# A change to a kernel

A Trainium2 kernel in Tile for eight cores. Each change is traced through the code before it is run; then its result is given, and at the end why.

## The inputs

From the reference program:

~~~python
D_MODEL = 2048
BATCH = 1
SEQ = 256
DEPTH = 2
HEAD_DIM = 128
N_ATTN_HEADS = D_MODEL // (2 * HEAD_DIM)
N_CONV_GROUPS = D_MODEL // (2 * HEAD_DIM)
D_ATTN = N_ATTN_HEADS * HEAD_DIM
D_CONV = N_CONV_GROUPS * HEAD_DIM
D_MIX = D_ATTN + D_CONV
D_IN = 3 * D_ATTN + 3 * D_CONV
SPLIT_POINTS = (D_ATTN, 2 * D_ATTN, 3 * D_ATTN, 3 * D_ATTN + D_CONV, 3 * D_ATTN + 2 * D_CONV)
D_FF = 4 * D_MODEL
CONV_WIDTH = 3
DILATED_CONFIGS = ((128, 1), (512, 4), (2048, 16))
BAND_BLOCK = 128
ROPE_THETA = 10000.0
DEEPNORM_ALPHA = (2 * DEPTH) ** 0.25
DEEPNORM_BETA = (8 * DEPTH) ** -0.25
MOD_SCALE = 0.1
LN_EPS = 1e-5
RMS_EPS = 1e-6
NEG_INF = -1e30
kernel_name = "hymba_dilated_attn_shortconv_deepnorm_adaln"
_drawn_inputs = setup_float32
def setup_float32(seed: int = 0) -> dict:
    key = jax.random.key(0)
    ks = jax.random.split(key, 16)
    f32 = jnp.float32
    col_scale = jnp.ones((D_IN,), f32).at[2 * D_ATTN:3 * D_ATTN].set(DEEPNORM_BETA)
    return {
        "x": jax.random.normal(ks[0], (BATCH, SEQ, D_MODEL), f32),
        "c": jax.random.normal(ks[1], (BATCH, D_MODEL), f32),
        "w_in": jax.random.normal(ks[2], (DEPTH, D_MODEL, D_IN), f32) * (D_MODEL ** -0.5) * col_scale,
        "conv_w": jax.random.normal(ks[3], (DEPTH, CONV_WIDTH, D_CONV), f32) * (CONV_WIDTH ** -0.5),
        "mix_norm_g": 1.0 + 0.02 * jax.random.normal(ks[4], (DEPTH, D_MIX), f32),
        "w_out": jax.random.normal(ks[5], (DEPTH, D_MIX, D_MODEL), f32) * (D_MIX ** -0.5) * DEEPNORM_BETA,
        "w_mod": jax.random.normal(ks[6], (DEPTH, D_MODEL, 6 * D_MODEL), f32) * (D_MODEL ** -0.5) * MOD_SCALE,
        "b_mod": 0.01 * jax.random.normal(ks[7], (DEPTH, 6 * D_MODEL), f32),
        "ln1_g": 1.0 + 0.02 * jax.random.normal(ks[8], (DEPTH, D_MODEL), f32),
        "ln1_b": 0.01 * jax.random.normal(ks[9], (DEPTH, D_MODEL), f32),
        "w_ff1": jax.random.normal(ks[10], (DEPTH, D_MODEL, D_FF), f32) * (D_MODEL ** -0.5) * DEEPNORM_BETA,
        "w_ff2": jax.random.normal(ks[11], (DEPTH, D_FF, D_MODEL), f32) * (D_FF ** -0.5) * DEEPNORM_BETA,
        "ln2_g": 1.0 + 0.02 * jax.random.normal(ks[12], (DEPTH, D_MODEL), f32),
        "ln2_b": 0.01 * jax.random.normal(ks[13], (DEPTH, D_MODEL), f32),
    }
def setup_float32(seed=0):
    import zlib
    import numpy as np
    out = dict(_drawn_inputs(seed))
    spreads = {}
    factors = {'mix_norm_g': 5.493, 'ln1_b': 3.199, 'ln2_b': 3.284}
    for name, (base, spread) in spreads.items():
        noise = np.random.default_rng([zlib.crc32(name.encode()), seed]).standard_normal(out[name].shape)
        drawn = base * np.exp(spread * noise) if base else spread * noise
        out[name] = __import__('jax').numpy.asarray(drawn.astype(out[name].dtype))
    for name, factor in factors.items():
        out[name] = (out[name] * factor).astype(out[name].dtype)
    return out
def setup_inputs():
    return {k: jnp.asarray(v).astype(jnp.bfloat16) for k, v in setup_float32(0).items()}
~~~

## The kernel

This version passes the check below.

~~~python
import math
import numpy as np
import concourse.bass as bass
from concourse import mybir
BF = mybir.dt.bfloat16
F32 = mybir.dt.float32
ALU = mybir.AluOpType
ACTF = mybir.ActivationFunctionType
ALL8 = ("core_a", "core_b", "hbm")
GROUPS = [list(range(8))]
D = 2048
S = 256
T = 128
L = 2
HD = 128
ALPHA = float((2 * L) ** 0.25)
LN_EPS = 1e-5
RMS_EPS = 1e-6
SCALE = HD ** -0.5
NEG = -1e30
NSLOT = 12
MAXOUT = 4
PW = 2 * (T + 2) + 4
def input_shard_spec():
    return {
        "x": (None, None, ALL8),
        "w_in": (None, None, "core_a"),
        "mix_norm_g": (None, ALL8),
        "w_out": (None, None, ALL8),
        "ln1_g": (None, ALL8),
        "ln1_b": (None, ALL8),
        "w_ff1": (None, None, ALL8),
        "w_ff2": (None, ALL8, None),
    }
def _tables():
    inv = (10000.0 ** (-np.arange(0, HD, 2, dtype=np.float32) / HD)).astype(np.float32)
    ang = np.arange(S, dtype=np.float32)[:, None] * inv[None, :]
    cos = np.concatenate([np.cos(ang), np.cos(ang)], -1).T
    sin = np.concatenate([np.sin(ang), np.sin(ang)], -1).T
    q = np.arange(S)[:, None]
    k = np.arange(S)[None, :]
    d = q - k
    m = ((d >= 0) & (d <= 128)).astype(np.int32)
    m = m + ((d >= 0) & (d % 4 == 0)) + ((d >= 0) & (d % 16 == 0))
    bm = np.where(m > 0, np.log(np.maximum(m, 1)) / SCALE, NEG)
    f = np.concatenate([cos, sin, bm[:128, :128], bm[128:, :]], axis=1)
    ident = np.eye(128)
    rot = np.zeros((128, 128))
    for j in range(64):
        rot[j + 64, j] = -1.0
        rot[j, j + 64] = 1.0
    bm_t = np.concatenate([ident, rot], axis=1)
    sel = np.zeros((8, 128, 4))
    for r in range(8):
        a = 1.0 if r < 4 else 0.0
        e = math.sqrt(RMS_EPS)
        sel[r] = [a, 1 - a, a * e, (1 - a) * e]
    return f.astype(np.float32), bm_t.astype(np.float32), sel.astype(np.float32)
def kernel(tc, ins, outs):
    import ml_dtypes
    nc = tc.nc
    out = outs[0]
    pid = nc.partition_id()
    f_np, b_np, sel_np = _tables()
    f_dram = nc.inline_tensor(f_np, name="tab_f")
    b_dram = nc.inline_tensor(b_np.astype(ml_dtypes.bfloat16), name="tab_b")
    sel_dram = nc.inline_tensor(sel_np.reshape(8 * 128, 4), name="tab_sel")
    ET = mybir.EngineType
    with (
        tc.sbuf_pool(name="const", bufs=1) as const,
        tc.sbuf_pool(name="wp", bufs=NSLOT) as wp,
        tc.sbuf_pool(name="comm", bufs=1) as comm,
        tc.sbuf_pool(name="work", bufs=2) as work,
        tc.sbuf_pool(name="half", bufs=1) as half,
        tc.psum_pool(name="pacc", bufs=3) as pacc,
        tc.psum_pool(name="patt", bufs=4) as patt,
        tc.psum_pool(name="pst", bufs=1) as pst,
        tc.manual_schedule(engines={ET.PE, ET.DVE, ET.Activation, ET.Pool, ET.SP}),
    ):
        st1 = const.tile([20, 256], BF, name="st1")
        st2 = const.tile([16, 256], BF, name="st2")
        tb = const.tile([128, 256], BF, name="tb")
        xt = const.tile([128, 2, 256], BF, name="xt")
        selt = const.tile([128, 4], F32, name="selt")
        gb = const.tile([2, D], BF, name="gb")
        tf = const.tile([128, 896], F32, name="tf")
        nc.sync.dma_start(out=st1[0:8, :], in_=ins["c"][0, :].rearrange("(k c) -> k c", k=8))
        nc.scalar.dma_start(out=tb[:], in_=b_dram[:, :])
        bview = ins["b_mod"][:, :].flatten().rearrange("(v r c) -> v r c", v=12, r=8)
        nc.scalar.dma_start(out=st1[8:20, :].unsqueeze(1), in_=bview[:, bass.ds(pid, 1), :])
        nc.scalar.dma_start(out=xt[:], in_=ins["x"][0].rearrange("(h p) d -> p h d", p=128))
        nc.scalar.preload_act_table_set("natural_log_exp_and_others")
        for i, n in enumerate(("ln1_g", "ln1_b")):
            nc.gpsimd.dma_start(out=st2[2 * i : 2 * i + 2, :], in_=ins[n][:, :])
        for i, n in enumerate(("ln2_g", "ln2_b")):
            nc.gpsimd.dma_start(out=st2[4 + 2 * i : 6 + 2 * i, :], in_=ins[n][:, bass.ds(pid * 256, 256)])
        nc.gpsimd.dma_start(out=st2[8:10, :], in_=ins["mix_norm_g"][:, :])
        cview = ins["conv_w"][:, :, :].rearrange("l w (j c) -> (l w) j c", j=4)
        nc.gpsimd.dma_start(out=st2[10:16, :].unsqueeze(1), in_=cview[:, bass.ds(pid % 4, 1), :])
        nc.gpsimd.dma_start(out=selt[:], in_=sel_dram[bass.ds(pid * 128, 128), :])
        ident = tb[:, 0:128]
        rotm = tb[:, 128:256]
        cos = tf[:, 0:256]
        sin = tf[:, 256:512]
        bm = [tf[:, 512:640], tf[:, 640:896]]
        am, cm, esc, ebi = (selt[:, i : i + 1] for i in range(4))
        ones = const.tile([128, 128], BF, name="ones")
        nc.vector.memset(ones[:], 1.0)
        sgn = const.tile([128, 2], BF, name="sgn")
        nc.vector.memset(sgn[:, 0:1], -1.0 / D)
        nc.vector.memset(sgn[:, 1:2], 1.0 / D)
        epst = const.tile([128, 1], F32, name="epst")
        nc.vector.memset(epst[:], LN_EPS)
        identf = const.tile([128, 128], F32, name="identf")
        nc.vector.tensor_copy(identf[:], ident)
        prm1 = const.tile([128, 2, 20], F32, name="prm1")
        prm2 = const.tile([128, 2, 16], F32, name="prm2")
        def params(stage, prm, n):
            pt0 = pst.tile([128, 2, n], BF, name="st")
            for t in range(2):
                nc.tensor.transpose(pt0[:, t, :], stage[:, t * 128 : (t + 1) * 128], ident[0:n, 0:n])
            nc.vector.tensor_copy(prm[:], pt0[:])
        params(st1, prm1, 20)
        ex = const.tile([128, 2, 8], F32, name="ex")
        nc.scalar.activation(ex[:], prm1[:, :, 0:8], ACTF.Exp, scale=-1.0)
        nc.vector.tensor_scalar(ex[:], ex[:], 1.0, None, op0=ALU.add)
        nc.vector.reciprocal(ex[:], ex[:])
        cond = const.tile([128, 8, 2], BF, name="cond")
        nc.vector.tensor_tensor(
            cond[:].rearrange("p k t -> p t k"), ex[:], prm1[:, :, 0:8], op=ALU.mult
        )
        def lnp(i, l):
            return prm2[:, :, 2 * i + l]
        ubuf, vbuf, mbuf, rbuf = {}, {}, {}, {}
        for h in range(2):
            ubuf[h] = comm.tile([128, 8, PW], BF, name="uall%d" % h)
            mbuf[h] = comm.tile([128, 8, 2 * T], BF, name="mall%d" % h)
            rbuf[h] = comm.tile([128, 8, 2 * T], BF, name="rall%d" % h)
            vbuf[h] = comm.tile([128, 8, PW], BF, name="vall%d" % h)
        shared = [b[:] for b in (*ubuf.values(), *vbuf.values(), *mbuf.values(), *rbuf.values())]
        chain = []
        sync_dep = mybir.DependencyInfo(mybir.DependencyClass.Sync, mybir.DependencyReason.DATA)
        def stream(dst, src):
            d = nc.sync.dma_start(out=dst, in_=src)
            if len(chain) >= MAXOUT:
                tc.add_manual_dep(d.ins, chain[-MAXOUT].ins.name, sync_dep, reason="pace")
            chain.append(d)
        def load(src, k, parts=4):
            w = wp.tile([128, 4096], BF, name="w")
            wv = w[:].rearrange("p (k c) -> p k c", k=k)
            for a in range(0, k, k // parts):
                stream(wv[:, a : a + k // parts], src[:, a : a + k // parts])
            return wv
        def load_mod(l, v):
            src = ins["w_mod"][l].rearrange("(k p) (v c) -> p k v c", p=128, v=6)
            return load(src[:, :, v, bass.ds(pid * 256, 256)], 16)
        def load_in(l, s):
            src = ins["w_in"][l].rearrange("(k p) (s c) -> p k s c", p=128, s=3)
            return load(src[:, :, s, bass.ds((pid % 4) * 256, 256)], 16)
        def load_out(l):
            return load(ins["w_out"][l].rearrange("(k p) c -> p k c", p=128), 16)
        def load_ff1(l, j):
            src = ins["w_ff1"][l].rearrange("(k p) c -> p k c", p=128)
            return load(src[:, :, j * 256 : (j + 1) * 256], 16)
        def load_ff2(l, j):
            src = ins["w_ff2"][l].rearrange("(k p) c -> p k c", p=128)
            return load(src[:, :, j * 512 : (j + 1) * 512], 8)
        modt = const.tile([128, L, 6, 2], F32, name="modt")
        def mod_vec(l, v, wv):
            pm = pst.tile([128, 2], F32, name="st")
            for t in range(2):
                for k in range(16):
                    nc.tensor.matmul(
                        pm[:, t : t + 1],
                        wv[:, k, t * 128 : (t + 1) * 128],
                        cond[:, k // 2, k % 2 : k % 2 + 1],
                        start=k == 0,
                        stop=k == 15,
                    )
            m = modt[:, l, v, :]
            b = prm1[:, :, 8 + l * 6 + v]
            if v in (1, 2, 4, 5):
                nc.vector.scalar_tensor_tensor(m, pm[:], 1.0, b, op0=ALU.add, op1=ALU.add)
            else:
                nc.vector.tensor_tensor(m, pm[:], b, op=ALU.add)
        fold = const.tile([128, L, 2, 4, 2], F32, name="fold")
        def fold_vec(l, which, sc, sh):
            g, b = lnp(2 * which, l), lnp(2 * which + 1, l)
            f = fold[:, l, which]
            nc.vector.tensor_tensor(f[:, 0, :], g, sc, op=ALU.mult)
            nc.vector.tensor_tensor(f[:, 1, :], b, sc, op=ALU.mult)
            nc.vector.tensor_tensor(f[:, 1, :], f[:, 1, :], sh, op=ALU.add)
            nc.vector.tensor_scalar(f[:, 2, :], g, ALPHA, None, op0=ALU.mult)
            nc.vector.tensor_scalar(f[:, 3, :], b, ALPHA, None, op0=ALU.mult)
        xres = [const.tile([128, 2, T], F32, name="xres%d" % h) for h in range(2)]
        kT = const.tile([128, 2, S], BF, name="kT")
        vT = const.tile([128, 2, 2, T], BF, name="vT")
        pc = const.tile([128, 2, 2 + S], BF, name="pc")
        nc.vector.memset(pc[:], 0.0)
        wd = const.tile([128, L, 3, 2, 128], BF, name="wd")
        hT = [const.tile([128, 8, T], BF, name="hT%d" % h) for h in range(2)]
        abr = const.tile([2, 4, 256], BF, name="abr")
        def conv_diag(l):
            for i in range(3):
                for g in range(2):
                    nc.scalar.activation(
                        wd[:, l, i, g], ident, ACTF.Identity,
                        scale=prm2[:, g, 10 + 3 * l + i : 11 + 3 * l + i],
                    )
        with tc.collective(replica_groups=GROUPS, shared_outs=shared, sems=20) as cc:
            sems = iter(cc.sems)
            def allgather(dst, src):
                r = next(sems)
                inc = cc.remote_dma_broadcast_einops(
                    dst[:].bitcast(F32), src[:].bitcast(F32), remote_sem=r, repeat="R p f -> S p R f"
                )
                cc.wait_inc(r, inc, acquire=[dst[:]])
            def alltoall(dst, src):
                r = next(sems)
                inc = cc.remote_dma_broadcast_einops(
                    dst[:], src[:], remote_sem=r, rearrange="R p S f -> S p R f"
                )
                cc.wait_inc(r, inc, acquire=[dst[:]])
            def moving(buf, k, n):
                o = (k % 2) * (T + 2)
                return buf[:, k // 2, o : o + n]
            def proj_mm(ps, w, buf, g, n, more):
                for k in range(16):
                    nc.tensor.matmul(
                        ps[:, g, 0:n],
                        w[:, k, g * 128 : (g + 1) * 128],
                        moving(buf, k, n),
                        start=k == 0 and (g == 0 or not more),
                        stop=k == 15 and not more,
                    )
            def ab_rows(ps, s):
                abb = work.tile([128, 2, 2], BF, name="abb")
                nc.vector.tensor_copy(abb[:], ps[:, :, T : T + 2])
                pt = pst.tile([2, 2, 128], BF, name="st")
                for g in range(2):
                    nc.tensor.transpose(pt[:, g, :], abb[:, g, :], ident)
                nc.scalar.activation(
                    abr[:, s, :], pt[:].rearrange("p g c -> p (g c)"), ACTF.Identity
                )
            def rank2(ps, s, rows):
                for g in range(2):
                    nc.tensor.matmul(
                        ps[:, g, 0:T],
                        abr[:, s, g * 128 : (g + 1) * 128],
                        rows[:],
                        start=False,
                        stop=g == 1,
                    )
            def rank2_apart(ps, s, rows):
                pc2 = patt.tile([128, 2, T], F32, name="att")
                for g in range(2):
                    nc.tensor.matmul(
                        pc2[:, g], abr[:, s, g * 128 : (g + 1) * 128], rows[:], start=True, stop=True
                    )
                cr = work.tile([128, 2, T], F32, name="cr")
                nc.scalar.activation(cr[:], pc2[:], ACTF.Identity)
                t1 = work.tile([128, 2, T], F32, name="t1")
                nc.vector.tensor_tensor(t1[:], ps[:, :, 0:T], cr[:], op=ALU.add)
                return t1
            def ln_send(ps, gate, f, h, dst, extra=True):
                us = half.tile([128, PW], BF, name="us%d" % h)
                uv = us[:, 0 : 2 * T + 4].rearrange("p (t c) -> p t c", t=2)
                if extra:
                    nc.vector.tensor_copy(uv[:, :, T:], f[:, 0:2, :].rearrange("p i t -> p t i"))
                else:
                    nc.vector.memset(uv[:, :, T:], 0.0)
                z = half.tile([128, 2, T], F32, name="z%d" % h)
                zb = half.tile([128, 2, T], BF, name="zb%d" % h)
                zq = half.tile([128, 2, T], BF, name="zq%d" % h)
                for t in range(2):
                    nc.vector.scalar_tensor_tensor(
                        z[:, t, :], ps[:, t, :], gate[:, t : t + 1], xres[h][:, t, :],
                        op0=ALU.mult, op1=ALU.add,
                    )
                    nc.scalar.activation(zb[:, t], z[:, t], ACTF.Identity)
                    nc.scalar.activation(zq[:, t], z[:, t], ACTF.Square)
                for t in range(2):
                    nc.vector.tensor_scalar(
                        uv[:, t, 0:T], z[:, t, :], f[:, 0, t : t + 1], None, op0=ALU.mult
                    )
                return us, z, zb, zq
            def ln_stats(st, dst):
                us, z, zb, zq = st
                pz = pst.tile([128, 2], F32, name="st")
                for i, a in enumerate((zb, zq)):
                    for t in range(2):
                        nc.tensor.matmul(
                            pz[:, i : i + 1], a[:, t, :], sgn[:, i : i + 1], start=t == 0, stop=t == 1
                        )
                nc.vector.tensor_copy(us[:, 2 * T + 4 :].bitcast(F32), pz[:])
                allgather(dst, us)
                return z
            def ln_recv(dst, key):
                s2 = work.tile([128, 2], F32, name="s2")
                nc.vector.tensor_reduce(
                    out=s2[:],
                    in_=dst[:, :, 2 * T + 4 :].bitcast(F32).rearrange("p r i -> p i r"),
                    axis=mybir.AxisListType.X,
                    op=ALU.add,
                )
                var = work.tile([128, 2], F32, name="var")
                nc.vector.scalar_tensor_tensor(
                    var[:, 0:1], s2[:, 0:1], s2[:, 0:1], s2[:, 1:2], op0=ALU.mult, op1=ALU.subtract
                )
                nc.vector.tensor_scalar(var[:, 0:1], var[:, 0:1], -1.0, 0.0, op0=ALU.mult, op1=ALU.max)
                rc = work.tile([128, 2], BF, name="rc")
                nc.vector.tensor_copy(rc[:, 0:1], s2[:, 0:1])
                nc.scalar.activation(var[:, 1:2], var[:, 0:1], ACTF.Ln, bias=epst[:])
                nc.scalar.activation(rc[:, 1:2], var[:, 1:2], ACTF.Exp, scale=0.5)
                cols = half.tile([128, 2], F32, name="cols" + key)
                nc.scalar.activation(cols[:, 0:1], var[:, 1:2], ACTF.Exp, scale=-0.5)
                nc.vector.tensor_tensor(cols[:, 1:2], cols[:, 0:1], s2[:, 0:1], op=ALU.mult)
                return rc, cols
            def ln_rows(rc, key):
                pt = pst.tile([2, T], BF, name="st")
                nc.tensor.transpose(pt[:], rc[:], ident)
                rows = half.tile([2, T], BF, name="rows" + key)
                nc.scalar.activation(rows[:], pt[:], ACTF.Identity)
                return rows
            def ln_bcast(cols, key):
                pb = pst.tile([128, 2, T], F32, name="st")
                for i in range(2):
                    nc.tensor.transpose(
                        pb[:, i, :], cols[:, i : i + 1].broadcast_to([128, 128]), identf[:]
                    )
                bc = half.tile([128, 2, T], F32, name="bc" + key)
                nc.scalar.activation(bc[:], pb[:], ACTF.Identity)
                return bc
            def new_xres(z, bc, f, h):
                rb = bc[:, 0].unsqueeze(1).broadcast_to([128, 2, T])
                nb = bc[:, 1].unsqueeze(1).broadcast_to([128, 2, T])
                nc.vector.tensor_tensor(z[:], z[:], rb, op=ALU.mult)
                nc.vector.tensor_tensor(z[:], z[:], nb, op=ALU.add)
                for t in range(2):
                    nc.scalar.activation(
                        xres[h][:, t, :], z[:, t, :], ACTF.Identity,
                        scale=f[:, 2, t : t + 1], bias=f[:, 3, t : t + 1],
                    )
            def attention(l, h, xb):
                cs = cos[:, h * T : (h + 1) * T].unsqueeze(1).broadcast_to([128, 2, T])
                sn = sin[:, h * T : (h + 1) * T].unsqueeze(1).broadcast_to([128, 2, T])
                qr = half.tile([128, 2, T], BF, name="qr%d" % h)
                nb = h + 1
                nk = nb * T
                for s, dst in ((0, qr[:]), (1, kT[:, :, h * T : (h + 1) * T])):
                    pr = patt.tile([128, 2, T], F32, name="att")
                    nc.tensor.matmul(pr[:], rotm, xb[:, s], start=True, stop=True)
                    t1 = work.tile([128, 2, T], F32, name="t1")
                    nc.vector.tensor_tensor(t1[:], xb[:, s], cs, op=ALU.mult)
                    t2 = work.tile([128, 2, T], F32, name="t2")
                    nc.vector.tensor_tensor(t2[:], pr[:], sn, op=ALU.mult)
                    nc.vector.tensor_tensor(dst, t1[:], t2[:], op=ALU.add)
                    yield
                sc = []
                for g in range(2):
                    pss = patt.tile([128, nk], F32, name="att")
                    nc.tensor.matmul(pss[:], qr[:, g, :], kT[:, g, 0:nk], start=True, stop=True)
                    sm = work.tile([128, 256], F32, name="sm")
                    mx = work.tile([128, 2], F32, name="mx")
                    nc.vector.tensor_tensor_reduce(
                        out=sm[:, 0:nk], in0=pss[:], in1=bm[h], op0=ALU.add, op1=ALU.max,
                        scale=1.0, scalar=-3.0e38, accum_out=mx[:, 0:1],
                    )
                    nc.vector.tensor_scalar(mx[:, 1:2], mx[:, 0:1], -SCALE, None, op0=ALU.mult)
                    p = work.tile([128, 256], BF, name="p")
                    nc.scalar.activation(
                        p[:, 0:nk], sm[:, 0:nk], ACTF.Exp, bias=mx[:, 1:2], scale=SCALE
                    )
                    sc.append(p)
                yield
                pv = patt.tile([128, 2, T], BF, name="att")
                for g in range(2):
                    nc.tensor.transpose(pv[:, g, :], xb[:, 2, g, :], ident)
                nc.vector.tensor_copy(vT[:, :, h, :], pv[:])
                o = 2 + h * T
                nc.vector.tensor_tensor(pc[:, :, o : o + T], xb[:, 1], xb[:, 2], op=ALU.mult)
                yield
                pt = half.tile([128, 2, 2, T], BF, name="pt%d" % h)
                for g in range(2):
                    ppt = patt.tile([128, 2, T], BF, name="att")
                    for b in range(nb):
                        nc.tensor.transpose(ppt[:, b, :], sc[g][:, b * T : (b + 1) * T], ident)
                    nc.vector.tensor_copy(pt[:, g, 0:nb], ppt[:, 0:nb])
                pcv = patt.tile([128, 2, T], F32, name="att")
                for g in range(2):
                    for i in range(3):
                        nc.tensor.matmul(
                            pcv[:, g, :], wd[:, l, i, g], pc[:, g, o - 2 + i : o - 2 + i + T],
                            start=i == 0, stop=i == 2,
                        )
                cv = half.tile([128, 2, T], F32, name="cv%d" % h)
                nc.vector.scalar_tensor_tensor(
                    cv[:], pcv[:], cm, xb[:, 0], op0=ALU.mult, op1=ALU.mult
                )
                yield
                po = [patt.tile([128, T], F32, name="att") for g in range(2)]
                pl = patt.tile([128, 2, T], F32, name="att")
                osel = half.tile([128, 2, T], F32, name="osel%d" % h)
                sq = half.tile([128, 2, T], BF, name="sq%d" % h)
                l2 = half.tile([128, 2, T], BF, name="l2%d" % h)
                for g in range(2):
                    for b in range(nb):
                        nc.tensor.matmul(
                            po[g][:], vT[:, g, b, :], pt[:, g, b, :], start=b == 0, stop=b == nb - 1
                        )
                for b in range(nb):
                    nc.tensor.matmul(pl[:], ones[:], pt[:, :, b, :], start=b == 0, stop=b == nb - 1)
                for g in range(2):
                    nc.vector.scalar_tensor_tensor(
                        osel[:, g], po[g][:], am, cv[:, g], op0=ALU.mult, op1=ALU.add
                    )
                    nc.scalar.activation(sq[:, g], osel[:, g], ACTF.Square)
                nc.scalar.activation(l2[:], pl[:], ACTF.Square, scale=esc, bias=ebi)
                yield
                rr = half.tile([128, 2, T], F32, name="rr%d" % h)
                ms = half.tile([128, 2 * T], BF, name="ms%d" % h)
                for g in range(2):
                    pms = patt.tile([128, T], F32, name="att")
                    nc.tensor.matmul(pms[:], ones[:], sq[:, g], start=True, stop=False)
                    nc.tensor.matmul(pms[:], ones[:], l2[:, g], start=False, stop=True)
                    nc.scalar.activation(rr[:, g], pms[:], ACTF.Ln, scale=1.0 / HD)
                    nc.scalar.activation(rr[:, g], rr[:, g], ACTF.Exp, scale=-0.5)
                    nc.vector.scalar_tensor_tensor(
                        ms[:, g * T : (g + 1) * T], osel[:, g], prm2[:, g, 8 + l : 9 + l], rr[:, g],
                        op0=ALU.mult, op1=ALU.mult,
                    )
                allgather(mbuf[h], ms)
                yield
            pend = {}
            w0, w1_ = load_mod(0, 0), load_mod(0, 1)
            ws = [load_in(0, 0)]
            stream(tf[:, 0:512], f_dram[:, 0:512])
            ws.append(load_in(0, 1))
            stream(tf[:, 512:896], f_dram[:, 512:896])
            ws.append(load_in(0, 2))
            px = []
            for h in range(2):
                p = patt.tile([128, 2, T], BF, name="att")
                for t in range(2):
                    nc.tensor.transpose(p[:, t, :], xt[:, h, t * 128 : (t + 1) * 128], ident)
                nc.vector.tensor_scalar(xres[h][:], p[:], ALPHA, None, op0=ALU.mult)
                px.append(p)
            us0 = []
            for h in range(2):
                us = half.tile([128, PW], BF, name="us%d" % h)
                nc.vector.memset(us[:, 2 * T :], 0.0)
                uv = us[:, 0 : 2 * T + 4].rearrange("p (t c) -> p t c", t=2)
                nc.vector.memset(uv[:, :, T:], 0.0)
                us0.append((us, uv))
            mod_vec(0, 0, w0)
            mod_vec(0, 1, w1_)
            for h in range(2):
                us, uv = us0[h]
                for t in range(2):
                    nc.vector.tensor_scalar(
                        uv[:, t, 0:T], px[h][:, t, :],
                        modt[:, 0, 1, t : t + 1], modt[:, 0, 0, t : t + 1],
                        op0=ALU.mult, op1=ALU.add,
                    )
                allgather(ubuf[h], us)
            params(st2, prm2, 16)
            conv_diag(0)
            zin = {}
            bcs = {}
            for l in range(L):
                last = l == L - 1
                wm = {v: load_mod(l, v) for v in (2, 4, 3)}
                wo = load_out(l)
                xb = [half.tile([128, 3, 2, T], BF, name="xb%d" % h) for h in range(2)]
                att = [attention(l, h, xb[h]) for h in range(2)]
                pss = {}
                fin = fold[:, 0, 1]
                def sec_mm(h, s, g):
                    if g == 0:
                        pss[h, s] = pacc.tile([128, 2, T + 2], F32, name="acc")
                    n = T + 2 if l > 0 and h == 0 else T
                    proj_mm(pss[h, s], ws[s], ubuf[h], g, n, l > 0 and h == 1)
                def sec_out(h, s):
                    ps = pss[h, s]
                    if l == 0:
                        nc.scalar.activation(xb[h][:, s], ps[:, :, 0:T], ACTF.Identity)
                    else:
                        rb = bcs[h][:, 0].unsqueeze(1).broadcast_to([128, 2, T])
                        if h == 0:
                            src = rank2_apart(ps, s, pend[h][0])
                        else:
                            rank2(ps, s, pend[h][0])
                            src = ps[:, :, 0:T]
                        nc.vector.tensor_tensor(xb[h][:, s], src[:], rb, op=ALU.mult)
                def sec(h, s):
                    sec_mm(h, s, 0)
                    sec_mm(h, s, 1)
                    sec_out(h, s)
                def A():
                    next(att[0])
                def B():
                    next(att[1])
                def recv(h):
                    pend[h] = ln_recv(ubuf[h], "u%d" % h)
                def rows(h):
                    pend[h] = (ln_rows(pend[h][0], "u%d" % h), pend[h][1])
                    bcs[h] = ln_bcast(pend[h][1], "u%d" % h)
                if l == 0:
                    sec(0, 0)
                    sec(1, 0)
                    sec(0, 1)
                    A()
                    sec(1, 1)
                    A()
                    B()
                    sec(0, 2)
                    A()
                    B()
                    sec_mm(1, 2, 0)
                    A()
                    sec_mm(1, 2, 1)
                    sec_out(1, 2)
                    A()
                    B()
                    A()
                    B()
                    B()
                    A()
                    B()
                    B()
                else:
                    recv(0)
                    sec_mm(0, 0, 0)
                    sec_mm(0, 0, 1)
                    rows(0)
                    sec_mm(0, 1, 0)
                    ab_rows(pss[0, 0], 0)
                    sec_mm(0, 1, 1)
                    sec_out(0, 0)
                    recv(1)
                    sec_mm(0, 2, 0)
                    ab_rows(pss[0, 1], 1)
                    sec_mm(0, 2, 1)
                    A()
                    sec_out(0, 1)
                    ab_rows(pss[0, 2], 2)
                    sec_mm(1, 0, 0)
                    sec_out(0, 2)
                    rows(1)
                    A()
                    sec_mm(1, 0, 1)
                    sec_out(1, 0)
                    A()
                    sec_mm(1, 1, 0)
                    A()
                    B()
                    sec_mm(1, 1, 1)
                    sec_out(1, 1)
                    A()
                    sec_mm(1, 2, 0)
                    A()
                    B()
                    sec_mm(1, 2, 1)
                    sec_out(1, 2)
                    A()
                    B()
                    B()
                    B()
                    B()
                    B()
                    new_xres(zin[0], bcs[0], fin, 0)
                    new_xres(zin[1], bcs[1], fin, 1)
                for v in (2, 4, 3):
                    mod_vec(l, v, wm[v])
                fold_vec(l, 0, modt[:, l, 4], modt[:, l, 3])
                w1 = [load_ff1(l, j) for j in range(4)]
                if last:
                    wm5 = load_mod(l, 5)
                w2 = [load_ff2(l, j) for j in range(3)]
                if not last:
                    wm0 = load_mod(l + 1, 0)
                w2.append(load_ff2(l, 3))
                if not last:
                    wm5 = load_mod(l, 5)
                    wm1 = load_mod(l + 1, 1)
                if not last:
                    wnext = [load_in(l + 1, s) for s in range(3)]
                f1 = fold[:, l, 0]
                zf = {}
                def out_mm(h, ps, t):
                    for k in range(16):
                        nc.tensor.matmul(
                            ps[:, t, :],
                            wo[:, k, t * 128 : (t + 1) * 128],
                            mbuf[h][:, k // 2, (k % 2) * T : (k % 2 + 1) * T],
                            start=k == 0,
                            stop=k == 15,
                        )
                po = [pacc.tile([128, 2, T], F32, name="acc") for h in range(2)]
                out_mm(0, po[0], 0)
                out_mm(0, po[0], 1)
                st = ln_send(po[0], modt[:, l, 2], f1, 0, vbuf[0])
                out_mm(1, po[1], 0)
                zf[0] = ln_stats(st, vbuf[0])
                out_mm(1, po[1], 1)
                st = ln_send(po[1], modt[:, l, 2], f1, 1, vbuf[1])
                zf[1] = ln_stats(st, vbuf[1])
                if l == 0:
                    nc.gpsimd.dma_start(out=gb[0:1, :], in_=ins["ln2_g"][L - 1 : L, :])
                    nc.gpsimd.dma_start(out=gb[1:2, :], in_=ins["ln2_b"][L - 1 : L, :])
                pf = {}
                rws, bcf = {}, {}
                def f_mm(h, j, g):
                    if g == 0:
                        pf[h, j] = pacc.tile([128, 2, T + 2], F32, name="acc")
                    proj_mm(pf[h, j], w1[j], vbuf[h], g, T + 2 if h == 0 else T, h == 1)
                def f_out(h, j):
                    ps = pf[h, j]
                    if h == 0:
                        src = rank2_apart(ps, j, rws[h][0])
                    else:
                        rank2(ps, j, rws[h][0])
                        src = ps[:, :, 0:T]
                    r = work.tile([128, 2, T], F32, name="r")
                    rb = bcf[h][:, 0].unsqueeze(1).broadcast_to([128, 2, T])
                    nc.vector.scalar_tensor_tensor(
                        r[:], src[:], 0.0, rb, op0=ALU.max, op1=ALU.mult
                    )
                    nc.scalar.activation(hT[h][:, 2 * j : 2 * j + 2, :], r[:], ACTF.Square)
                def f_recv(h):
                    rws[h] = ln_recv(vbuf[h], "v%d" % h)
                def f_rows(h):
                    rws[h] = (ln_rows(rws[h][0], "v%d" % h), rws[h][1])
                    bcf[h] = ln_bcast(rws[h][1], "v%d" % h)
                f_recv(0)
                f_mm(0, 0, 0)
                f_mm(0, 0, 1)
                f_rows(0)
                f_mm(0, 1, 0)
                ab_rows(pf[0, 0], 0)
                f_mm(0, 1, 1)
                f_out(0, 0)
                f_recv(1)
                f_mm(1, 0, 0)
                ab_rows(pf[0, 1], 1)
                f_mm(1, 0, 1)
                f_out(0, 1)
                f_rows(1)
                f_mm(1, 1, 0)
                f_out(1, 0)
                f_mm(1, 1, 1)
                f_out(1, 1)
                for j in (2, 3):
                    f_mm(0, j, 0)
                    f_mm(0, j, 1)
                    f_mm(1, j, 0)
                    ab_rows(pf[0, j], j)
                    f_mm(1, j, 1)
                    f_out(0, j)
                    f_out(1, j)
                new_xres(zf[0], bcf[0], f1, 0)
                new_xres(zf[1], bcf[1], f1, 1)
                if not last:
                    conv_diag(l + 1)
                fs = [half.tile([128, 8, 2 * T], BF, name="fs%d" % h) for h in range(2)]
                def g_mm(h, j):
                    ps = pacc.tile([128, 4, T], F32, name="acc")
                    for i in range(4):
                        for k in range(8):
                            nc.tensor.matmul(
                                ps[:, i, :],
                                w2[j][:, k, i * 128 : (i + 1) * 128],
                                hT[h][:, k, :],
                                start=k == 0,
                                stop=k == 7,
                            )
                    nc.scalar.activation(
                        fs[h][:, 2 * j : 2 * j + 2, :].rearrange("p s f -> p (s f)"),
                        ps[:].rearrange("p i f -> p (i f)"),
                        ACTF.Identity,
                    )
                f2 = fold[:, l, 1]
                def reduce_send(h):
                    ps = pacc.tile([128, 2, T], F32, name="acc")
                    for r in range(8):
                        nc.tensor.matmul(
                            ps[:].rearrange("p t f -> p (t f)"), ident, rbuf[h][:, r, :],
                            start=r == 0, stop=r == 7,
                        )
                    return ln_send(ps, modt[:, l, 5], f2, h, ubuf[h], extra=not last)
                if last:
                    mod_vec(l, 5, wm5)
                    nc.vector.tensor_copy(f2[:, 0, :], lnp(2, l))
                g_mm(0, 0)
                g_mm(0, 1)
                g_mm(1, 0)
                g_mm(0, 2)
                g_mm(1, 1)
                if not last:
                    mod_vec(l + 1, 0, wm0)
                g_mm(0, 3)
                alltoall(rbuf[0], fs[0])
                g_mm(1, 2)
                g_mm(1, 3)
                alltoall(rbuf[1], fs[1])
                if not last:
                    mod_vec(l, 5, wm5)
                    mod_vec(l + 1, 1, wm1)
                    fold_vec(l, 1, modt[:, l + 1, 1], modt[:, l + 1, 0])
                st = reduce_send(0)
                zin[0] = ln_stats(st, ubuf[0])
                st = reduce_send(1)
                zin[1] = ln_stats(st, ubuf[1])
                def finish(h):
                    rc, cols = ln_recv(ubuf[h], "u%d" % h)
                    rows = ln_rows(rc, "u%d" % h)
                    yt = half.tile([128, D], BF, name="yt%d" % h)
                    for c in range(4):
                        py = (pacc if c % 2 else patt).tile([128, 512], F32, name="acc" if c % 2 else "att")
                        for j in range(4):
                            k = 4 * c + j
                            nc.tensor.matmul(
                                py[:, j * 128 : (j + 1) * 128], moving(ubuf[h], k, T), ident,
                                start=j == 0, stop=False,
                            )
                        nc.tensor.matmul(
                            py[:], rows[:], gb[:, c * 512 : (c + 1) * 512], start=False, stop=True
                        )
                        ysl = yt[:, c * 512 : (c + 1) * 512]
                        if c % 2:
                            nc.vector.tensor_scalar(ysl, py[:], cols[:, 0:1], None, op0=ALU.mult)
                        else:
                            nc.scalar.activation(ysl, py[:], ACTF.Identity, scale=cols[:, 0:1])
                        if c % 2:
                            nc.sync.dma_start(
                                out=out[0, h * T : (h + 1) * T, (c - 1) * 512 : (c + 1) * 512],
                                in_=yt[:, (c - 1) * 512 : (c + 1) * 512],
                            )
                if last:
                    finish(0)
                    finish(1)
                else:
                    ws = wnext
~~~

## The check

Each version is built for the chip and then run in the instruction-level simulator with its race detector on. The run must end, and the outputs must be finite and agree with the reference within bounds. A version can fail by a data race, a semaphore race, a deadlock, NaN or inf, wrong values, a read of memory that it has not written, or a refusal by the build. The simulator fills memory that was never written with NaN and refuses most reads of bytes that still belong to an earlier tile. Tile gives a tile its slot at its first write; tiles of one tag take their slots in the order in which the code first writes them, while other ready work may be reordered; a deadlock over slots is found when the kernel is built.

## Change 1, to the kernel above

~~~diff
--- before.py
+++ after.py
@@ -73,8 +73,8 @@
         tc.sbuf_pool(name="work", bufs=2) as work,
         tc.sbuf_pool(name="half", bufs=1) as half,
         tc.psum_pool(name="pacc", bufs=3) as pacc,
-        tc.psum_pool(name="patt", bufs=4) as patt,
-        tc.psum_pool(name="pst", bufs=1) as pst,
+        tc.psum_pool(name="patt", bufs=3) as patt,
+        tc.psum_pool(name="pst", bufs=2) as pst,
         tc.manual_schedule(engines={ET.PE, ET.DVE, ET.Activation, ET.Pool, ET.SP}),
     ):
         st1 = const.tile([20, 256], BF, name="st1")
@@ -106,6 +106,12 @@
         am, cm, esc, ebi = (selt[:, i : i + 1] for i in range(4))
         ones = const.tile([128, 128], BF, name="ones")
         nc.vector.memset(ones[:], 1.0)
+        zz = const.tile([128, 512], BF, name="zz")
+        nc.vector.memset(zz[:], 0.0)
+        def warm(n):
+            pw = pst.tile([128, 512], F32, name="st")
+            for _ in range(n):
+                nc.tensor.matmul(pw[:], ones[:], zz[:], start=True, stop=True)
         sgn = const.tile([128, 2], BF, name="sgn")
         nc.vector.memset(sgn[:, 0:1], -1.0 / D)
         nc.vector.memset(sgn[:, 1:2], 1.0 / D)
@@ -233,9 +239,12 @@
                         start=k == 0 and (g == 0 or not more),
                         stop=k == 15 and not more,
                     )
-            def ab_rows(ps, s):
-                abb = work.tile([128, 2, 2], BF, name="abb")
-                nc.vector.tensor_copy(abb[:], ps[:, :, T : T + 2])
+            abbs = {}
+            def ab_copy(ps, s):
+                abbs[s] = work.tile([128, 2, 2], BF, name="abb")
+                nc.vector.tensor_copy(abbs[s][:], ps[:, :, T : T + 2])
+            def ab_rows(s):
+                abb = abbs[s]
                 pt = pst.tile([2, 2, 128], BF, name="st")
                 for g in range(2):
                     nc.tensor.transpose(pt[:, g, :], abb[:, g, :], ident)
@@ -257,18 +266,10 @@
                     nc.tensor.matmul(
                         pc2[:, g], abr[:, s, g * 128 : (g + 1) * 128], rows[:], start=True, stop=True
                     )
-                cr = work.tile([128, 2, T], F32, name="cr")
-                nc.scalar.activation(cr[:], pc2[:], ACTF.Identity)
                 t1 = work.tile([128, 2, T], F32, name="t1")
-                nc.vector.tensor_tensor(t1[:], ps[:, :, 0:T], cr[:], op=ALU.add)
+                nc.vector.tensor_tensor(t1[:], ps[:, :, 0:T], pc2[:], op=ALU.add)
                 return t1
             def ln_send(ps, gate, f, h, dst, extra=True):
-                us = half.tile([128, PW], BF, name="us%d" % h)
-                uv = us[:, 0 : 2 * T + 4].rearrange("p (t c) -> p t c", t=2)
-                if extra:
-                    nc.vector.tensor_copy(uv[:, :, T:], f[:, 0:2, :].rearrange("p i t -> p t i"))
-                else:
-                    nc.vector.memset(uv[:, :, T:], 0.0)
                 z = half.tile([128, 2, T], F32, name="z%d" % h)
                 zb = half.tile([128, 2, T], BF, name="zb%d" % h)
                 zq = half.tile([128, 2, T], BF, name="zq%d" % h)
@@ -279,13 +280,22 @@
                     )
                     nc.scalar.activation(zb[:, t], z[:, t], ACTF.Identity)
                     nc.scalar.activation(zq[:, t], z[:, t], ACTF.Square)
+                return [None, z, zb, zq, f, extra]
+            def ln_scale(st, h):
+                _, z, _, _, f, extra = st
+                us = half.tile([128, PW], BF, name="us%d" % h)
+                uv = us[:, 0 : 2 * T + 4].rearrange("p (t c) -> p t c", t=2)
                 for t in range(2):
                     nc.vector.tensor_scalar(
                         uv[:, t, 0:T], z[:, t, :], f[:, 0, t : t + 1], None, op0=ALU.mult
                     )
-                return us, z, zb, zq
+                if extra:
+                    nc.vector.tensor_copy(uv[:, :, T:], f[:, 0:2, :].rearrange("p i t -> p t i"))
+                else:
+                    nc.vector.memset(uv[:, :, T:], 0.0)
+                st[0] = us
             def ln_stats(st, dst):
-                us, z, zb, zq = st
+                us, z, zb, zq, _, _ = st
                 pz = pst.tile([128, 2], F32, name="st")
                 for i, a in enumerate((zb, zq)):
                     for t in range(2):
@@ -505,6 +515,13 @@
                 def rows(h):
                     pend[h] = (ln_rows(pend[h][0], "u%d" % h), pend[h][1])
                     bcs[h] = ln_bcast(pend[h][1], "u%d" % h)
+                def recv(h):
+                    pend[h] = ln_recv(ubuf[h], "u%d" % h)
+                def rows(h):
+                    pend[h] = (ln_rows(pend[h][0], "u%d" % h), pend[h][1])
+                    bcs[h] = ln_bcast(pend[h][1], "u%d" % h)
+                def M(v):
+                    mod_vec(l, v, wm[v])
                 if l == 0:
                     sec(0, 0)
                     sec(1, 0)
@@ -523,55 +540,65 @@
                     A()
                     B()
                     A()
-                    B()
-                    B()
-                    A()
-                    B()
-                    B()
+                    M(2)
+                    B()
+                    B()
+                    A()
+                    B()
+                    M(4)
+                    B()
+                    M(3)
+                    warm(6)
                 else:
                     recv(0)
                     sec_mm(0, 0, 0)
                     sec_mm(0, 0, 1)
+                    ab_copy(pss[0, 0], 0)
                     rows(0)
                     sec_mm(0, 1, 0)
-                    ab_rows(pss[0, 0], 0)
+                    ab_rows(0)
                     sec_mm(0, 1, 1)
+                    ab_copy(pss[0, 1], 1)
                     sec_out(0, 0)
+                    sec_mm(0, 2, 0)
+                    ab_rows(1)
+                    sec_mm(0, 2, 1)
+                    ab_copy(pss[0, 2], 2)
+                    sec_out(0, 1)
                     recv(1)
-                    sec_mm(0, 2, 0)
-                    ab_rows(pss[0, 1], 1)
-                    sec_mm(0, 2, 1)
-                    A()
-                    sec_out(0, 1)
-                    ab_rows(pss[0, 2], 2)
                     sec_mm(1, 0, 0)
+                    A()
+                    ab_rows(2)
+                    sec_mm(1, 0, 1)
                     sec_out(0, 2)
+                    A()
+                    sec_mm(1, 1, 0)
                     rows(1)
                     A()
-                    sec_mm(1, 0, 1)
                     sec_out(1, 0)
-                    A()
-                    sec_mm(1, 1, 0)
-                    A()
-                    B()
                     sec_mm(1, 1, 1)
+                    A()
                     sec_out(1, 1)
-                    A()
+                    B()
                     sec_mm(1, 2, 0)
                     A()
                     B()
                     sec_mm(1, 2, 1)
+                    A()
                     sec_out(1, 2)
-                    A()
-                    B()
-                    B()
-                    B()
-                    B()
-                    B()
+                    M(2)
+                    B()
+                    A()
+                    B()
+                    M(4)
+                    B()
+                    M(3)
+                    B()
+                    warm(4)
+                    B()
+                    warm(6)
                     new_xres(zin[0], bcs[0], fin, 0)
                     new_xres(zin[1], bcs[1], fin, 1)
-                for v in (2, 4, 3):
-                    mod_vec(l, v, wm[v])
                 fold_vec(l, 0, modt[:, l, 4], modt[:, l, 3])
                 w1 = [load_ff1(l, j) for j in range(4)]
                 if last:
@@ -600,10 +627,12 @@
                 out_mm(0, po[0], 0)
                 out_mm(0, po[0], 1)
                 st = ln_send(po[0], modt[:, l, 2], f1, 0, vbuf[0])
+                ln_scale(st, 0)
                 out_mm(1, po[1], 0)
                 zf[0] = ln_stats(st, vbuf[0])
                 out_mm(1, po[1], 1)
                 st = ln_send(po[1], modt[:, l, 2], f1, 1, vbuf[1])
+                ln_scale(st, 1)
                 zf[1] = ln_stats(st, vbuf[1])
                 if l == 0:
                     nc.gpsimd.dma_start(out=gb[0:1, :], in_=ins["ln2_g"][L - 1 : L, :])
@@ -632,32 +661,39 @@
                 def f_rows(h):
                     rws[h] = (ln_rows(rws[h][0], "v%d" % h), rws[h][1])
                     bcf[h] = ln_bcast(rws[h][1], "v%d" % h)
+                warm(4)
                 f_recv(0)
                 f_mm(0, 0, 0)
                 f_mm(0, 0, 1)
+                ab_copy(pf[0, 0], 0)
                 f_rows(0)
                 f_mm(0, 1, 0)
-                ab_rows(pf[0, 0], 0)
+                ab_rows(0)
                 f_mm(0, 1, 1)
+                ab_copy(pf[0, 1], 1)
                 f_out(0, 0)
+                f_mm(1, 0, 0)
+                ab_rows(1)
                 f_recv(1)
-                f_mm(1, 0, 0)
-                ab_rows(pf[0, 1], 1)
                 f_mm(1, 0, 1)
                 f_out(0, 1)
+                f_mm(1, 1, 0)
                 f_rows(1)
-                f_mm(1, 1, 0)
+                f_mm(1, 1, 1)
                 f_out(1, 0)
-                f_mm(1, 1, 1)
-                f_out(1, 1)
                 for j in (2, 3):
                     f_mm(0, j, 0)
+                    if j == 2:
+                        f_out(1, 1)
                     f_mm(0, j, 1)
+                    ab_copy(pf[0, j], j)
+                    if j == 3:
+                        f_out(1, 2)
                     f_mm(1, j, 0)
-                    ab_rows(pf[0, j], j)
+                    ab_rows(j)
                     f_mm(1, j, 1)
                     f_out(0, j)
-                    f_out(1, j)
+                f_out(1, 3)
                 new_xres(zf[0], bcf[0], f1, 0)
                 new_xres(zf[1], bcf[1], f1, 1)
                 if not last:
@@ -701,16 +737,21 @@
                 g_mm(0, 3)
                 alltoall(rbuf[0], fs[0])
                 g_mm(1, 2)
+                if not last:
+                    mod_vec(l, 5, wm5)
                 g_mm(1, 3)
                 alltoall(rbuf[1], fs[1])
+                st = reduce_send(0)
                 if not last:
-                    mod_vec(l, 5, wm5)
                     mod_vec(l + 1, 1, wm1)
                     fold_vec(l, 1, modt[:, l + 1, 1], modt[:, l + 1, 0])
-                st = reduce_send(0)
+                ln_scale(st, 0)
                 zin[0] = ln_stats(st, ubuf[0])
+                warm(4)
                 st = reduce_send(1)
+                ln_scale(st, 1)
                 zin[1] = ln_stats(st, ubuf[1])
+                warm(6)
                 def finish(h):
                     rc, cols = ln_recv(ubuf[h], "u%d" % h)
                     rows = ln_rows(rc, "u%d" % h)
~~~

### Trace

1. Hunks in order.
 - PSUM pools: `patt` 4 to 3 slots, `pst` 1 to 2, `pacc` stays 3.
 - New const tile `zz` [128,512] bf16, memset to 0. `warm(n)` writes a [128,512] fp32 tile of tag `st`.
 - `ab_rows` is split: `ab_copy` (DVE reads columns T:T+2 of an `acc` tile into `abbs[s]`) and `ab_rows(s)` (PE transpose, ACT copy to `abr`).
 - `rank2_apart`: the SBUF tile `cr` is removed; the add now takes `ps` and `pc2`.
 - `ln_send` is split; `us` is now made and filled in `ln_scale`.
 - `recv` and `rows` are defined a second time; `M(v)` wraps `mod_vec`.
 - The attention schedule of layer 1 is reordered, `M(2)`, `M(4)`, `M(3)` go inside the schedules of both layers, and the later `for v in (2, 4, 3)` loop is removed.
 - `ln_scale` calls follow the `vbuf` sends.
 - The FF1 schedule is reordered.
 - In the tail, `mod_vec(l, 5, wm5)` moves up, `reduce_send(0)` moves before `fold_vec`, and `ln_scale` and `warm` are added.

2. PSUM space. Slots are padded to a bank: 3 + 3 + 2 = 8 banks, and the Trainium skill's PSUM page gives 8 banks. `pw` is 512 × 4 = 2048 bytes, exactly one bank. It fits. SBUF gains 1 KiB for `zz` and loses two slots of `cr` at 1 KiB each, so it shrinks.

3. Do three `att` slots deadlock? The largest group in one attention stage is `po[0]`, `po[1]`, `pl`: three tiles. Their readers (`osel`, `l2`) are in the same stage. Stage 5 has two `ppt` and `pcv`, each evacuated there. `px` holds two while no other `att` tile is written, and both are read before the first attention stage. `rank2_apart` holds one and reads it at once. Every slot wanted is freed by instructions earlier in code order, so no cycle forms.

4. `warm`. Operands are `ones` [128,128] and `zz` [128,512], both bf16 in SBUF and both memset before the first call. N = 512 meets the one-bank limit. Each matmul has `start=True`, so the repeated writes overwrite. `pw` has no reader; its slot is released after its last matmul. Its bank is its own, so clearing its bits touches no open group. Closed.

5. `ab_copy` and `abbs`. In layer 1: `ab_copy(pss[0, 0], 0)`, `ab_rows(0)`, `ab_copy(pss[0, 1], 1)`, `ab_rows(1)`, `ab_copy(pss[0, 2], 2)`, `ab_rows(2)`. At most one `abb` waits at a time, against two slots. Each copy follows `sec_mm(.., 1)`, so both g halves are written. In FF1, j = 0, 1, 2, 3 each pair the same way. `f_out(1, 2)` at j == 3 reads `abr[:, 2]`, written by `ab_rows(2)` on the previous trip.

6. `rank2_apart`: what are the operands of the new line?
 `nc.vector.tensor_tensor(t1[:], ps[:, :, 0:T], pc2[:], op=ALU.add)`
 `ps` is `pss[h, s]` or `pf[h, j]`, made by `pacc.tile`, a PSUM pool. `pc2 = patt.tile([128, 2, T], F32, name="att")` is PSUM too. Both tensor inputs of one VectorE instruction are in PSUM. The Trainium skill's PSUM page allows at most one tensor input from PSUM there; given two, the chip reads the second as zeros and reports no error. The exemptions, pointer scalars and the MATCH_VALUE_LOAD pairs, do not cover this: `pc2[:]` is a full [128,2,128] tensor. The removed `cr` was what kept the instruction within the rule, since ACT moved `pc2` to SBUF first.

7. Is the line reached? `f_out(0, 0)` in layer 0 takes `src = rank2_apart(ps, j, rws[h][0])`, since h == 0. All four j reach it, and in layer 1 `sec_out(0, s)` for s = 0, 1, 2 as well. It is emitted on every schedule. If it built and acted as the chip does, `pc2`, which carries the mean and shift correction of the layer norm, would be added as zero. Token half 0 would then lose that term in every FF1 block.

8. Do other DVE lines share the fault? `mod_vec` pairs `pm` with `prm1` in SBUF; `scalar_tensor_tensor(cv[:], pcv[:], cm, xb[:, 0])` has one PSUM tensor; `f_out` with h = 1 pairs `ps` with `bcf` in SBUF. Only `rank2_apart` has two.

9. `ln_scale`. `us` is written by columns: `uv[:, t, 0:T]` for t = 0, 1; `uv[:, :, T:]` by copy or memset; then 2T+4 onward by `ln_stats`. That is 260 + 4 = 264 = PW columns, all before `allgather(dst, us)`. `st` is a list, so `st[0] = us` holds. In the tail, `reduce_send(0)` only uses `modt[:, l, 5]`, written by the moved `mod_vec`; `fold_vec(l, 1, ...)` precedes `ln_scale(st, 0)`, which reads `f[:, 0]` and `f[:, 1]`. In the last layer `f2[:, 0, :]` is copied earlier and `extra` is False. Closed.

10. Attention counts. Each generator yields 7 times. Layer 1 calls A 7 times and B 7 times. A1 follows `sec_out(0, 0)`, A2 follows `sec_out(0, 1)`, A4 follows `sec_out(0, 2)`; B1 follows `sec_out(1, 0)`, B2 `sec_out(1, 1)`, B4 `sec_out(1, 2)`. B3 reads `kT` of both halves, written by A2 and B2. Layer 0 keeps 7 and 7. No StopIteration.

11. `acc` slots in FF1 (three). `pf[1,1]` comes after `f_out(0, 0)` and `f_out(0, 1)`. At j = 2, `pf[1,1]` and `pf[0,2]` are live, and `f_out(1, 1)` is before `pf[1,2]`. At j = 3, `pf[1,2]` and `pf[0,3]` are live, then `f_out(1, 2)` precedes `pf[1,3]`. `f_out(1, 1)` falls between the two g groups of `pf[0,2]`, but its matmuls write `pf[1,1]`'s bank. In layer 1, `sec_out(0, 0)` precedes `pss[0, 2]` and `sec_out(0, 1)` precedes `pss[1, 0]`. No deadlock.

12. `f_mm(1, 0, 0)` now reads `vbuf[1]` before `f_recv(1)`. The wait belongs to `allgather`, `cc.wait_inc(r, inc, acquire=[dst[:]])`, not to `ln_recv`, so any later reader is ordered behind it. The number of collectives and semaphores does not change.

13. Weighing. Slots, accumulation groups, order and coverage close. One fault remains, certain on every schedule: `tensor_tensor` with `ps` and `pc2` both in PSUM. It breaks a hardware operand rule that can be read off the instruction when it is built, since both operands' memories are static. The Trainium skill states what the chip does, not whether the builder tests for it. The likelier first failure is a refusal; if the instruction got through, the zeroed correction would give wrong values.

Verdict before the run: the build refuses it (chance of passing: 13 in 100).

### Result

The version was refused by the build.

~~~text
AssertionError: tensor_tensor: in0 and in1 cannot both be in PSUM; an instruction reads at most one non-scalar input from PSUM (copy one to SBUF first)
~~~

## Trying a fix

Step 6 found this fault. In the message, `in0` is `ps[:, :, 0:T]`, a `pacc` tile, and `in1` is `pc2[:]`, a `patt` tile. A repair must move one of them to SBUF; `t1` can hold the copy, so `cr` stays removed.

~~~diff
--- before.py
+++ after.py
@@ -268,5 +268,6 @@
                     )
                 t1 = work.tile([128, 2, T], F32, name="t1")
-                nc.vector.tensor_tensor(t1[:], ps[:, :, 0:T], pc2[:], op=ALU.add)
+                nc.scalar.activation(t1[:], pc2[:], ACTF.Identity)
+                nc.vector.tensor_tensor(t1[:], ps[:, :, 0:T], t1[:], op=ALU.add)
                 return t1
             def ln_send(ps, gate, f, h, dst, extra=True):
~~~

The add now reads `ps` from PSUM and `t1` from SBUF, and rewrites `t1` in place at the same addresses, in fp32. No tile is added, so SBUF and the eight PSUM banks are unchanged. The copy needs only `pc2` and a `t1` slot, both served by earlier code. The remaining risk is a fault the refusal hid, such as the unread `pw` tiles or the reordered schedules. The orders of `p`, `acc` and `att` slots recount cleanly, so passing is likely. Chance of passing: 88 in 100.

The patched version passed the check.

The run confirms that the copy into `t1` ends the refusal and that no further fault stops the check; the patched version was not run on a chip. The patch cures the fault. It gives up one part of the change, since the ScalarE pass over `pc2` returns, though `cr` stays removed. "A repair must move one of them to SBUF" is too strong: `rank2` adds the same correction inside PSUM for h = 1.

## Why change 1 failed

The rule that decides the case is that a VectorE instruction takes at most one tensor input from PSUM. The build's message states it, and the Trainium skill's PSUM page gives the same limit, with pointer scalars exempt. Before change 1, the ScalarE copy into SBUF protected this add. The build checks the rule at the instruction, whatever the schedule around it.

On a chip. The build refuses this version, so no program exists and nothing reaches a chip.

The trace in hindsight. Step 6 decided it: it named both pools of the two operands and what the removed `cr` had done. Step 8 holds too: the other VectorE lines pass in the patched version. One statement is false.
- Step 9: "`reduce_send(0)` only uses `modt[:, l, 5]`". It also reads `ident` and `rbuf[0]` in its matmuls, and `xres[0]` through `ln_send`. The order it was meant to show still holds, since `mod_vec(l, 5, wm5)` stands before it in both layers.

Step 13 left open whether the builder tests the operand rule; the message settles that it does. The passes of steps 3, 4, 5, 9, 10, 11 and 12 are supported by the patched version, which keeps those lines and passed the check.

To carry over. When a change hands a PSUM tile straight to a VectorE instruction as a tensor input, for instance by deleting a copy out of PSUM, trace the other tensor input to its pool: at most one of the two may be in PSUM, and pointer scalars do not count.
